# A change to a kernel

A Trainium2 kernel in Tile. Each change is traced through the code before it is run; then its result is given, and at the end why.

## The inputs

From the reference program:

~~~python
D_MODEL = 2048
BATCH = 1
SEQ = 256
DEPTH = 2
N_MEM = 256
GRID_W = 64
HEAD_DIM = 128
MIX_WIDTH = D_MODEL
MEM_HEADS = 4
MEM_WIDTH = MEM_HEADS * HEAD_DIM
TOK_WIDTH = MIX_WIDTH - MEM_WIDTH
CHUNK = 128
A_GROUPS = TOK_WIDTH // HEAD_DIM
A_GROUP_DIM = HEAD_DIM
Q_HEADS = TOK_WIDTH // HEAD_DIM
KV_HEADS = 4
Q_PER_KV = Q_HEADS // KV_HEADS
KV_WIDTH = KV_HEADS * HEAD_DIM
Q_BLOCK = 128
ROPE_THETA = 10000.0
ROPE_PAIRS = HEAD_DIM // 4
D_FF = ((8 * D_MODEL // 3 + 255) // 256) * 256
N_MIXERS = 2
N_A = (DEPTH + 1) // 2
N_B = DEPTH // 2
EPS = 1e-6
kernel_name = "hybrid_gmlp_axial_gqa_memory_encoder"
_drawn_inputs = setup_inputs
def setup_inputs(seed: int = 0) -> dict:
    key = jax.random.key(seed)
    ks = jax.random.split(key, 20)
    f32 = jnp.float32
    def nrm(k, shape, fan_in):
        return jax.random.normal(k, shape, f32) * (fan_in ** -0.5)
    def gain(k, shape):
        return 1.0 + 0.02 * jax.random.normal(k, shape, f32)
    return {
        "x": jax.random.normal(ks[0], (BATCH, SEQ, D_MODEL), f32),
        "mem": jax.random.normal(ks[1], (BATCH, N_MEM, D_MODEL), f32),
        "g_mix": gain(ks[2], (DEPTH, D_MODEL)),
        "g_ffn": gain(ks[3], (DEPTH, D_MODEL)),
        "w_in_a": nrm(ks[4], (N_A, D_MODEL, 2 * TOK_WIDTH + MEM_WIDTH), D_MODEL),
        "g_v_a": gain(ks[5], (N_A, TOK_WIDTH)),
        "w_spatial": nrm(ks[6], (N_A, A_GROUPS, CHUNK, CHUNK), CHUNK),
        "b_spatial": 0.02 * jax.random.normal(ks[7], (N_A, A_GROUPS, CHUNK), f32),
        "w_in_b": nrm(ks[8], (N_B, D_MODEL, TOK_WIDTH + 2 * KV_WIDTH + MEM_WIDTH), D_MODEL),
        "g_q_b": gain(ks[9], (N_B, HEAD_DIM)),
        "g_k_b": gain(ks[10], (N_B, HEAD_DIM)),
        "g_mem": gain(ks[11], (DEPTH, D_MODEL)),
        "w_mem_kv": nrm(ks[12], (DEPTH, D_MODEL, 2 * MEM_WIDTH), D_MODEL),
        "g_mq": gain(ks[13], (DEPTH, HEAD_DIM)),
        "g_mk": gain(ks[14], (DEPTH, HEAD_DIM)),
        "w_out": nrm(ks[15], (DEPTH, MIX_WIDTH, D_MODEL), MIX_WIDTH),
        "w_gate_up": nrm(ks[16], (DEPTH, D_MODEL, 2 * D_FF), D_MODEL),
        "w_down": nrm(ks[17], (DEPTH, D_FF, D_MODEL), D_FF),
    }
def setup_inputs(seed=0):
    import zlib
    import numpy as np
    out = dict(_drawn_inputs(seed))
    spreads = {}
    factors = {'g_mix': 3.162,
     'g_ffn': 3.025,
     'g_v_a': 4.681,
     'b_spatial': 4.845,
     'g_q_b': 8.0,
     'g_k_b': 8.0,
     'g_mem': 8.0,
     'g_mq': 8.0,
     'g_mk': 8.0}
    for name, (base, spread) in spreads.items():
        noise = np.random.default_rng([zlib.crc32(name.encode()), seed]).standard_normal(out[name].shape)
        drawn = base * np.exp(spread * noise) if base else spread * noise
        out[name] = __import__('jax').numpy.asarray(drawn.astype(out[name].dtype))
    for name, factor in factors.items():
        out[name] = (out[name] * factor).astype(out[name].dtype)
    return out
~~~

## The kernel

This version passes the check below.

~~~python
from contextlib import ExitStack
import numpy as np
import concourse.bass as bass
import concourse.tile as tile
from concourse import mybir
from concourse.masks import make_identity
from concourse._compat import with_exitstack
F32 = mybir.dt.float32
F32R = mybir.dt.float32r
U16 = mybir.dt.uint16
AF = mybir.ActivationFunctionType
ALU = mybir.AluOpType
AX = mybir.AxisListType
P = 128
D = 2048
S = 256
DEPTH = 2
HD = 128
TOK = 1536
MEMW = 512
DFF = 5632
GRID_W = 64
ROPE_THETA = 10000.0
EPS = 1e-6
NB = 512
NT = S // P
KD = D // P
KC2 = 2
KC4 = 4
MIX_TILES = 36
FFN_TILES = 26
W_TILES = 3
RAW_TILES = 4
KC3 = 3
COLUMNS = ("mix", "ffn", "mem")
class Parts:
    def __init__(self):
        self.ap, self.whole = {}, {}
    def put(self, kc, t, hi, lo):
        self.ap[kc, t] = (hi, lo)
    def get(self, kc, t):
        return self.ap[kc, t]
@with_exitstack
def encoder(ctx: ExitStack, tc: tile.TileContext, x, x_t, mem, mem_t, columns, w_in_a, g_v_a, spatial_t, w_in_b,
            g_q_b, g_k_b, w_mem_kv, g_mq, g_mk, w_out, w_gate_up, w_down, rope_c, rope_s, out):
    nc = tc.nc
    PS = bass.MemoryType.PSUM
    const = ctx.enter_context(tc.tile_pool(name="const", bufs=1))
    xp = ctx.enter_context(tc.tile_pool(name="xp", bufs=1))
    hp = ctx.enter_context(tc.tile_pool(name="hp", bufs=16))
    wp = ctx.enter_context(tc.tile_pool(name="wp", bufs=W_TILES))
    kp = ctx.enter_context(tc.tile_pool(name="kp", bufs=2))
    sp = ctx.enter_context(tc.tile_pool(name="sp", bufs=4))
    psa = ctx.enter_context(tc.tile_pool(name="psa", bufs=4, space=PS))
    room = {}
    uid = [0]
    def nm(s):
        uid[0] += 1
        return f"{s}_{uid[0]}"
    def big(dt=F32, shape=None):
        return room["p"].tile(shape or [P, NB], dt, tag="a", name=nm("a"))
    def small(n, long=False):
        return sp.tile([P, n], F32, tag=f"{'r' if long else 's'}{n}", name=nm(f"s{n}"), bufs=8 if long else 6)
    def open_rooms(scope, name, tiles, banks):
        room["p"] = scope.enter_context(tc.tile_pool(name=name, bufs=tiles, reuse_waits="tile"))
        room["m"] = scope.enter_context(tc.tile_pool(name=f"ps_{name}", bufs=4 // banks, space=PS))
        room["banks"] = banks
    def banks2():
        return room["m"].tile([P, 2, NB], F32, tag="m", name=nm("m"))
    def misc():
        if room["banks"] == 2:
            return banks2()[:, 0]
        return room["m"].tile([P, NB], F32, tag="m", name=nm("m"))
    def v4(a):
        return a.rearrange("p (c n) -> p c n", n=P)
    def bcast4(col):
        return col.unsqueeze(2).to_broadcast([P, 4, P])
    junk = kp.tile([P, 2 * P], F32, name="junk", bufs=1)
    clock = [0]
    queue = []
    def later(delay, fn):
        queue.append((clock[0] + delay, len(queue), fn))
    def tick():
        clock[0] += 1
        run_due(clock[0])
    def run_due(until):
        while True:
            due = sorted(q for q in queue if q is not None and q[0] <= until)
            if not due:
                return
            queue[due[0][1]] = None
            due[0][2]()
    def flush():
        run_due(1 << 30)
    ident = const.tile([P, P], F32, name="ident")
    make_identity(nc, ident)
    mhalf = const.tile([P, 8], F32, name="mhalf")
    nc.gpsimd.memset(mhalf, -0.5)
    X2 = [[xp.tile([P, 2, NB], F32, name=f"x_{t}_{i}") for i in range(2)] for t in range(NT)]
    X = [[X2[t][j // 2][:, j % 2] for j in range(4)] for t in range(NT)]
    def load_x(t, j):
        nc.sync.dma_start(X[t][j], x[0, t * P:(t + 1) * P, j * NB:(j + 1) * NB])
    cols = const.tile([P, len(COLUMNS) * 32 + 12], F32, name="cols")
    bcol = cols[:, len(COLUMNS) * 32:]
    def gslice(kind, l):
        at = 32 * COLUMNS.index(kind) + 16 * l
        return cols[:, at:at + 16]
    ghead, rope_t = {}, {}
    def held(tile, behind):
        nc.gpsimd.tensor_scalar(tile, behind, 1.0, 0.0, ALU.mult, ALU.add)
    def load_tables(l, behind=None):
        names = [(f"mq{l}", g_mq[l], True), (f"mk{l}", g_mk[l], False)]
        if l:
            names += [("q", g_q_b[0], True), ("k", g_k_b[0], False)]
            r = big()
            for i, (key, src) in enumerate((("c", rope_c), ("s", rope_s))):
                rope_t[key] = v4(r)[:, NT * i:NT * i + NT]
                nc.gpsimd.dma_start(rope_t[key], src.rearrange("(t p) d -> p t d", p=P))
        t = big()
        for i, (key, src, query) in enumerate(names):
            ghead[key] = t[:, i * P:(i + 1) * P]
            if behind is not None:
                held(ghead[key][:, :1], behind)
            nc.gpsimd.dma_start(ghead[key], src.partition_broadcast(P))
            if query:
                nc.gpsimd.tensor_scalar(ghead[key], ghead[key], HD ** -0.5, 0.0, ALU.mult, ALU.add)
    def rsqrt_mean(ss, n, width, r=None):
        m = small(n)
        nc.gpsimd.tensor_scalar(m, ss, 1.0 / width, EPS, ALU.mult, ALU.add)
        if r is None:
            r = small(n, long=True)
        nc.gpsimd.tensor_tensor(r, m, mhalf[:, :n], ALU.pow)
        return r
    def split(src, shape):
        hi = big(F32R, shape)
        lo = big(F32R, shape)
        nc.scalar.copy(hi, src)
        nc.vector.tensor_tensor(lo, src, hi.bitcast(F32), ALU.subtract)
        return hi, lo
    def matmul3(out, a, b, start, stop):
        nc.tensor.matmul(out, lhsT=a[0], rhs=b[0], start=start, stop=False)
        nc.tensor.matmul(out, lhsT=a[1], rhs=b[0], start=False, stop=False)
        nc.tensor.matmul(out, lhsT=a[0], rhs=b[1], start=False, stop=stop)
    def transpose4(src, dst):
        for c in range(4):
            nc.tensor.transpose(dst[:, c * P:(c + 1) * P], src[:, c * P:(c + 1) * P], ident)
    def turned(src, ticks, then, over=False):
        a, b = big(F32, [P, 4, P]), big(F32, [P, 4, P])
        planes, back = [i.bitcast(U16).rearrange("p c n -> p (c n)") for i in (a, b)]
        nc.scalar.copy(planes.rearrange("p (h n) -> p h n", h=2), src.bitcast(U16).rearrange("p (n h) -> p h n", h=2))
        nc.scalar.dma_start_transpose(back.rearrange("p (c n) -> p c n", n=P), planes)
        def finish():
            words = src.rearrange("p (c n) -> p c n", c=4) if over else a
            halves = (src.bitcast(U16) if over else planes).rearrange("p (n h) -> p n h", h=2)
            nc.scalar.copy(halves, back.rearrange("p (h n) -> p n h", h=2))
            then(words)
        later(ticks, finish)
    def square_sum(src, out):
        for i in range(2):
            nc.scalar.activation(junk, src[:, 2 * P * i:2 * P * (i + 1)], AF.Square, accum_out=out[:, i:i + 1])
    def norm_piece(src, t, j, g, parts, keep):
        tp = misc()
        transpose4(src, tp)
        gained(tp, t, j, g, parts, keep)
        return tp
    def kept(dt, shape):
        return hp.tile(shape, dt, tag="h", name=nm("h"))
    def gained(tp, t, j, g, parts, keep):
        hi = keep(F32R, [P, 4, P])
        lo = keep(F32R, [P, 4, P])
        for c in range(4):
            gc = g[:, 4 * j + c:4 * j + c + 1]
            nc.scalar.activation(hi[:, c, :], v4(tp)[:, c, :], AF.Copy, scale=gc)
            nc.vector.scalar_tensor_tensor(lo[:, c, :], v4(tp)[:, c, :], gc, hi[:, c, :].bitcast(F32), ALU.mult,
                                           ALU.subtract)
            parts.put(4 * j + c, t, hi[:, c, :], lo[:, c, :])
        parts.whole[j, t] = hi, lo
    def gained_pair(src, i, g, parts, keep):
        hi = keep(F32R, [P, 2, S])
        lo = keep(F32R, [P, 2, S])
        for c in range(2):
            gc = g[:, 2 * i + c:2 * i + c + 1]
            nc.scalar.activation(hi[:, c], src[:, c], AF.Copy, scale=gc)
            nc.vector.scalar_tensor_tensor(lo[:, c], src[:, c], gc, hi[:, c].bitcast(F32), ALU.mult, ALU.subtract)
            for t in range(NT):
                ts = slice(t * P, (t + 1) * P)
                parts.put(2 * i + c, t, hi[:, c, ts], lo[:, c, ts])
    class Norm:
        def __init__(self):
            self.ss = [small(8, long=True) for _ in range(NT)]
        def add(self, src, t, j):
            square_sum(src, self.ss[t][:, 2 * j:2 * j + 2])
        def finish(self, out=(None, None)):
            self.r = []
            for t in range(NT):
                tot = small(1)
                nc.vector.tensor_reduce(tot, self.ss[t], AX.X, ALU.add)
                self.r.append(rsqrt_mean(tot, 1, D, out[t]))
    def halves(raw, n, step=KC4):
        hi = wp.tile([P, KC4, NB], F32R, tag="whi", name=nm("whi"))[:, :n]
        lo = wp.tile([P, KC4, NB], F32R, tag="wlo", name=nm("wlo"))[:, :n]
        for c in range(0, n, step):
            cut = slice(c, min(c + step, n))
            nc.scalar.copy(hi[:, cut], raw[:, cut])
            nc.vector.tensor_tensor(lo[:, cut], raw[:, cut], hi[:, cut].bitcast(F32), ALU.subtract)
        return [(hi[:, c, :], lo[:, c, :]) for c in range(n)]
    class Linear:
        def __init__(self, parts, w, n0, nk=KD):
            self.parts, self.w, self.n0, self.left, self.first, self.raw = parts, w, n0, nk, True, {}
            self.acc = [psa.tile([P, NB], F32, tag="acc", name=nm("acc")) for _ in range(NT)]
        def fetch(self, k0, n, cuts=None, engine=nc.sync):
            if k0 not in self.raw:
                self.raw[k0] = wp.tile([P, KC4, NB], F32, tag="raw", name=nm("raw"), bufs=RAW_TILES)
            for c, m in cuts or [(0, n)]:
                src = self.w[(k0 + c) * P:(k0 + c + m) * P, self.n0:self.n0 + NB]
                engine.dma_start(self.raw[k0][:, c:c + m], src.rearrange("(c p) n -> p c n", p=P))
        def run(self, units, step=KC2):
            for k0, n in units:
                if k0 not in self.raw:
                    self.fetch(k0, n)
                raw = self.raw.pop(k0)
                parts = halves(raw[:, :n], n, step)
                for s in range(0, n, KC2):
                    m = min(KC2, n - s)
                    self.left -= m
                    for t in range(NT):
                        for c in range(m):
                            matmul3(self.acc[t], self.parts.get(k0 + s + c, t), parts[s + c],
                                    self.first and c == 0, self.left == 0 and c == m - 1)
                    self.first = False
                    tick()
            return self.acc
    kd = [(k, KC4) for k in range(0, KD, KC4)]
    def linear(parts, w, n0, units=kd, nk=KD):
        return Linear(parts, w, n0, nk).run(units)
    def activation_sums(a0, a1, apart=False):
        if apart:
            q = room["p"].tile([P, KC3, NB], F32, tag="T", name=nm("T"), bufs=2)[:, 0].rearrange("p (c n) -> p c n", n=P)
        else:
            q = big(F32, [P, 4, P])
        nc.vector.tensor_tensor(q[:, 0], a1[:, 0], a1[:, 1], ALU.subtract)
        nc.vector.tensor_tensor(q[:, 2], a1[:, 0], a0[:, 0], ALU.subtract)
        nc.vector.tensor_tensor(q[:, 1], a0[:, 0], q[:, 0], ALU.subtract)
        nc.vector.tensor_tensor(q[:, 3], a0[:, 1], q[:, 1], ALU.subtract)
        if apart:
            hi, lo = [kp.tile([P, 4, P], F32R, tag="sg", name=nm("sg"), bufs=2) for _ in range(2)]
            nc.scalar.copy(hi, q)
            nc.vector.tensor_tensor(lo, q, hi.bitcast(F32), ALU.subtract)
        else:
            hi, lo = split(q, [P, 4, P])
        return [(hi[:, i, :], lo[:, i, :]) for i in range(4)]
    class Columns(list):
        def __init__(self, whole):
            self.whole = whole
            super().__init__(whole[:, n] for n in range(2))
    class Pair:
        def __init__(self, parts, sums, w, na, nb, order, fast, into=None, onto=None):
            self.parts, self.sums, self.w, self.na, self.nb = parts, sums, w, na, nb
            self.into, self.onto = into, onto
            self.bank, self.two, self.part, self.ready = {}, {}, {}, {}
            self.order, self.fast = order, fast
            some = [i for i in order if i in fast]
            many = len(order) - len(some)
            self.of = {1: len(some), 5: len(some), 6: len(some), 7: len(some), 8: 2 * many}
            self.most = len(some) + 2 * many
            self.inmost = some[-1] if some else None
            self.out = into
        def run(self, follow=None):
            for n, i in enumerate(self.order):
                self.prepare(i)
                if n + 1 < len(self.order):
                    self.prepare(self.order[n + 1])
                elif follow:
                    follow.prepare(follow.order[0])
                (self.seven if i in self.fast else self.eight)(i, *self.ready.pop(i))
                if i == self.inmost:
                    self.inner()
        def prepare(self, i):
            if i in self.ready:
                return
            raw = self.fetch(i)
            self.ready[i] = (raw,)
            if i in self.fast:
                T = room["p"].tile([P, KC3, NB], F32, tag="T", name=nm("T"), bufs=2)
                w01 = raw[:, 0].unsqueeze(1).to_broadcast([P, 2, NB])
                nc.vector.tensor_tensor(T[:, :2], raw[:, 1:4:2], w01, ALU.add)
                nc.vector.tensor_tensor(raw[:, 0], T[:, 0], raw[:, 3], ALU.add)
                nc.vector.tensor_tensor(T[:, 2], raw[:, 0], raw[:, 2], ALU.add)
                self.ready[i] = raw, T
        def fetch(self, i):
            raw = wp.tile([P, KC4, NB], F32, tag="raw", name=nm("raw"), bufs=RAW_TILES)
            rows = slice(2 * i * P, (2 * i + 2) * P)
            for cut, n0 in ((slice(1, 3), self.na), (slice(0, 4, 3), self.nb)):
                nc.sync.dma_start(raw[:, cut], self.w[rows, n0:n0 + NB].rearrange("(c p) n -> p c n", p=P))
            return raw
        def add(self, name, a, b):
            if name not in self.bank:
                if name in (1, 5, 6, 7):
                    both = (1, 6) if name in (1, 6) else (5, 7)
                    self.two[both] = banks2()
                    self.bank.update({one: self.two[both][:, i] for i, one in enumerate(both)})
                else:
                    self.bank[name] = psa.tile([P, NB], F32, tag="acc", name=nm("acc"))
            self.part.setdefault(name, 0)
            self.part[name] += 1
            matmul3(self.bank[name], a, b, self.part[name] == 1, self.part[name] == self.of.get(name, self.most))
        def seven(self, i, raw, T):
            t2, w00, w10, w11 = halves(raw, KC4)
            t1, t3, t4 = halves(T, KC3)
            get, (q5, s2, q7, q3) = self.parts.get, self.sums[i]
            k0, k1 = 2 * i, 2 * i + 1
            inner = [(1, get(k0, 0), w00), (6, s2, t2), (5, q5, t1), (7, q7, t3)]
            outer = [(2, get(k1, 0), w10), (3, q3, w11), (4, get(k1, 1), t4)]
            if self.bank:
                inner, outer = inner[:2] + outer[:2], inner[2:] + outer[2:]
            for some in (inner, outer):
                for name, a, b in some:
                    self.add(name, a, b)
                tick()
        def eight(self, i, raw):
            done = i == self.order[-1]
            w01, w00, w10, w11 = halves(raw, 4)
            get, k0, k1 = self.parts.get, 2 * i, 2 * i + 1
            for t, names in ((0, (2, 3)), (1, (4, 8))):
                for name, pair in zip(names, ((w00, w10), (w01, w11))):
                    self.add(name, get(k0, t), pair[0])
                    self.add(name, get(k1, t), pair[1])
                if done:
                    self.outer(t)
                tick()
        def inner(self):
            b = self.bank
            E = room["p"].tile([P, 4, NB], F32, tag="e", name=nm("e"), bufs=1)
            nc.scalar.copy(E[:, 0], b[1])
            nc.vector.tensor_tensor(E[:, 3], b[6], E[:, 0], ALU.subtract)
            nc.vector.tensor_tensor(E[:, 1:3], self.two[5, 7], E[:, 3:].to_broadcast([P, 2, NB]), ALU.add)
            nc.vector.tensor_tensor(E[:, 3], b[5], E[:, 2], ALU.add)
            if self.into:
                for t in range(NT):
                    later(1 + t, lambda t=t: self.add_inner(E, t))
            self.whole = E
            self.out = self.into or [[E[:, 2 * t + n] for n in range(2)] for t in range(NT)]
        def add_inner(self, E, t):
            o = self.into[t]
            if t:
                nc.vector.tensor_tensor(o[0], o[0], E[:, 2], ALU.subtract)
                nc.vector.tensor_tensor(o[1], o[1], E[:, 3], ALU.add)
            else:
                nc.vector.tensor_tensor(o.whole, o.whole, E[:, :2], ALU.add)
        def outer(self, t):
            o = self.out
            for n, name in enumerate(((2, 3), (4, 8))[t]):
                op = ALU.subtract if name == 4 and not self.into else ALU.add
                nc.vector.tensor_tensor(o[t][n], self.bank[name], o[t][n], op)
            if self.onto:
                nc.gpsimd.dma_start(self.onto[t], self.whole[:, 2 * t:2 * t + 2], accum_op=ALU.add)
    def head_norm(acc, r, gain, rope=False):
        ss = small(8)
        for t in range(NT):
            for h in range(4):
                hs = slice(h * P, (h + 1) * P)
                nc.scalar.activation(junk[:, :P], acc[t][:, hs], AF.Square, scale=r[t],
                                     accum_out=ss[:, 4 * t + h:4 * t + h + 1])
        rh = rsqrt_mean(ss, 8, HD)
        res = []
        for t in range(NT):
            rr = small(4)
            nc.vector.tensor_scalar(rr, rh[:, 4 * t:4 * t + 4], r[t], None, ALU.mult)
            qn = big()
            for h in range(4):
                hs = slice(h * P, (h + 1) * P)
                nc.vector.scalar_tensor_tensor(qn[:, hs], acc[t][:, hs], rr[:, h:h + 1], gain, ALU.mult, ALU.mult)
            if rope:
                q5 = qn.rearrange("p (n a h e) -> p n a h e", a=2, h=2, e=32)
                t1 = big()
                nc.vector.tensor_tensor(v4(t1), v4(qn), rope_t["c"][:, t, :].unsqueeze(1).to_broadcast([P, 4, P]), ALU.mult)
                t2 = big()
                t25 = t2.rearrange("p (n a h e) -> p n a h e", a=2, h=2, e=32)
                rs4 = rope_t["s"][:, t, :].rearrange("p (a h e) -> p a h e", h=2, e=32)
                for h in range(2):
                    nc.vector.tensor_tensor(t25[:, :, :, h, :], q5[:, :, :, 1 - h, :],
                                            rs4[:, :, h, :].unsqueeze(1).to_broadcast([P, 4, 2, 32]), ALU.mult)
                nc.vector.tensor_tensor(t1, t1, t2, ALU.add)
                qn = t1
            res.append(qn)
        return res
    def heads_T(qn):
        hi = [big(F32R, [P, 2, S]) for _ in range(2)]
        lo = [big(F32R, [P, 2, S]) for _ in range(2)]
        for t in range(NT):
            ts = slice(t * P, (t + 1) * P)
            tp = misc()
            transpose4(qn[t], tp)
            for pr in range(2):
                src = v4(tp)[:, 2 * pr:2 * pr + 2, :]
                nc.scalar.copy(hi[pr][:, :, ts], src)
                nc.vector.tensor_tensor(lo[pr][:, :, ts], src, hi[pr][:, :, ts].bitcast(F32), ALU.subtract)
        return hi, lo
    def attend(qn, waits, keys, values, kv_of, kc0, parts, dma=False):
        st = {}
        def head(p, h):
            return p[0][h // 2][:, h % 2, :], p[1][h // 2][:, h % 2, :]
        def queries():
            st["qT"] = heads_T(qn)
        def scores(pr):
            for h in (2 * pr, 2 * pr + 1):
                kp_ = head(keys(), kv_of(h))
                qp_ = head(st["qT"], h)
                sc = misc()
                for t in range(NT):
                    ts = slice(t * P, (t + 1) * P)
                    matmul3(sc[:, t * S:(t + 1) * S], (qp_[0][:, ts], qp_[1][:, ts]), kp_, True, True)
                nmx = small(2)
                nc.vector.tensor_reduce(nmx, sc.rearrange("p (t k) -> p t k", t=NT), AX.X, ALU.max, negate=True)
                pe = big()
                sm = small(2)
                for t in range(NT):
                    nc.scalar.activation(pe[:, t * S:(t + 1) * S], sc[:, t * S:(t + 1) * S], AF.Exp,
                                         bias=nmx[:, t:t + 1], accum_out=sm[:, t:t + 1])
                rcp = small(2)
                nc.vector.reciprocal(rcp, sm)
                for t in range(NT):
                    nc.vector.tensor_scalar(pe[:, t * S:(t + 1) * S], pe[:, t * S:(t + 1) * S], rcp[:, t:t + 1], None,
                                            ALU.mult)
                st["p", h] = pe
        def turn(pr):
            for h in (2 * pr, 2 * pr + 1):
                pn = st["p", h]
                if dma:
                    def halves_of(whole, h=h):
                        hi, lo = split(whole.rearrange("p (t k) n -> p k t n", t=NT), [P, 2, NT, P])
                        st["t", h] = [a.rearrange("p k t n -> p (k t n)") for a in (hi, lo)]
                    turned(pn, 3, halves_of, True)
                    continue
                pt = misc()
                for t in range(NT):
                    for kc in range(2):
                        nc.tensor.transpose(pt[:, kc * S + t * P:kc * S + (t + 1) * P],
                                            pn[:, t * S + kc * P:t * S + (kc + 1) * P], ident)
                st["t", h] = split(pt, [P, NB])
        def weigh(pr):
            V = values()
            po = misc()
            for hh in range(2):
                h = 2 * pr + hh
                kv = kv_of(h)
                phi, plo = st["t", h]
                for kc in range(2):
                    vhi, vlo = V[kc]
                    vs, ks = slice(kv * P, (kv + 1) * P), slice(kc * S, (kc + 1) * S)
                    matmul3(po[:, hh * S:(hh + 1) * S], (vhi[:, vs], vlo[:, vs]), (phi[:, ks], plo[:, ks]),
                            kc == 0, kc == 1)
            hi, lo = split(po.rearrange("p (h s) -> p h s", h=2), [P, 2, S])
            for hh in range(2):
                for t in range(NT):
                    ts = slice(t * P, (t + 1) * P)
                    parts.put(kc0 + 2 * pr + hh, t, hi[:, hh, ts], lo[:, hh, ts])
        later(waits[0], queries)
        for wait, f in zip(waits[1:], (scores, turn, weigh)):
            for pr in range(2):
                later(wait + pr, lambda f=f, pr=pr: f(pr))
    def scaled(acc, r):
        res = []
        for t in range(NT):
            hi = big(F32R)
            lo = big(F32R)
            nc.scalar.activation(hi, acc[t], AF.Copy, scale=r[t])
            nc.vector.scalar_tensor_tensor(lo, acc[t], r[t], hi.bitcast(F32), ALU.mult, ALU.subtract)
            res.append((hi, lo))
        return res
    mem_r = [const.tile([P, 1], F32, name=f"mem_r{t}") for t in range(NT)]
    class Memory:
        def __init__(self, l):
            self.l, self.parts, self.r = l, Parts(), mem_r
            if l == 0:
                self.norm = Norm()
        def prep(self, delay, apart, behind=None):
            def load(i):
                m = big(shape=[P, 2, S])
                if behind:
                    held(m[:, 0, :1], behind.r[0])
                nc.gpsimd.dma_start(m, mem_t[:, 2 * i:2 * i + 2])
                later(3, lambda: gained_pair(m, i, gslice("mem", self.l), self.parts, big))
                if self.l == 0:
                    j, t = i // 2, i % 2
                    rows = big()
                    held(rows[:, :1], behind.r[0])
                    nc.gpsimd.dma_start(rows, mem[0, t * P:(t + 1) * P, j * NB:(j + 1) * NB])
                    later(3, lambda: squares(rows, j, t))
            def squares(rows, j, t):
                self.norm.add(rows, t, j)
                if (j, t) == (3, NT - 1):
                    self.norm.finish(self.r)
            for i in range(8):
                later(delay + apart * i, lambda i=i: load(i))
        def keys(self):
            acc = linear(self.parts, w_mem_kv[self.l], 0)
            kn = head_norm(acc, self.r, ghead[f"mk{self.l}"])
            def turn():
                self.kT = heads_T(kn)
            later(4, turn)
        def values(self):
            self.V = scaled(linear(self.parts, w_mem_kv[self.l], NB), self.r)
        def attend(self, acc, r, parts, waits, dma):
            attend(head_norm(acc, r, ghead[f"mq{self.l}"]), waits, lambda: self.kT, lambda: self.V, lambda h: h, TOK // P,
                   parts, dma)
    def add_residual(acc, j, norm, g, parts, dma):
        def turn(t):
            if dma:
                turned(X[t][j], 2, lambda a: gained(a.rearrange("p c n -> p (c n)"), t, j, g, parts, kept))
            else:
                norm_piece(X[t][j], t, j, g, parts, kept)
            norm.add(X[t][j], t, j)
            if j == 3 and t == NT - 1:
                norm.finish()
        for t in range(NT):
            if acc:
                nc.vector.tensor_tensor(X[t][j], acc[t], X[t][j], ALU.add)
            later(1 + t, lambda t=t: turn(t))
    def residual_turns(j, norm, g, parts):
        add_residual(None, j, norm, g, parts, j < 2)
    hT = Parts()
    norm = Norm()
    for l in range(DEPTH):
        scope = ExitStack()
        open_rooms(scope, f"mix{l}", MIX_TILES, 1)
        cat = Parts()
        m = Memory(l)
        if l == 0:
            w = w_in_a[0]
            v = [[None] * 3 for _ in range(NT)]
            sb = [[None] * 3 for _ in range(NT)]
            ssv = [small(6, long=True) for _ in range(NT)]
            rv = [None] * NT
            wsT = [None] * 3
            gv = [None] * 3
            def load_spatial(i):
                wsT[i] = big()
                nc.gpsimd.dma_start(v4(wsT[i]), spatial_t[i])
                gv[i] = big()
                nc.gpsimd.dma_start(gv[i], g_v_a[0, i * NB:(i + 1) * NB].partition_broadcast(P))
            def gate_rms(t):
                tot = small(1)
                nc.vector.tensor_reduce(tot, ssv[t], AX.X, ALU.add)
                rv[t] = rsqrt_mean(tot, 1, TOK)
                for c in range(3):
                    nc.vector.scalar_tensor_tensor(v[t][c], v[t][c], rv[t], gv[c], ALU.mult, ALU.mult)
            def gate(t, c):
                sps = misc()
                for g in range(4):
                    gs = slice(g * P, (g + 1) * P)
                    nc.tensor.matmul(sps[:, gs], lhsT=wsT[c][:, gs], rhs=v[t][c][:, gs], start=True, stop=True)
                sb[t][c] = v[t][c]
                nc.vector.tensor_tensor(v4(sb[t][c]), v4(sps), bcast4(bcol[:, 4 * c:4 * c + 4]), ALU.add)
            def turn_u(us, t, c):
                def parts(whole):
                    hi, lo = split(whole, [P, 4, P])
                    for i in range(4):
                        cat.put(4 * c + i, t, hi[:, i, :], lo[:, i, :])
                turned(us, 3, parts, True)
            def load_turned(i):
                turned_x[i] = big(shape=[P, 2, S])
                nc.sync.dma_start(turned_x[i], x_t[:, 2 * i:2 * i + 2])
            def first_piece(i):
                gained_pair(turned_x.pop(i), i, gslice("mix", 0), hT, kept)
            def first_squares(j):
                for t in range(NT):
                    norm.add(X[t][j], t, j)
            def warm_up(n):
                bank = misc()
                for _ in range(n):
                    nc.tensor.matmul(bank[:, :P], lhsT=ident, rhs=ident, start=True, stop=True)
            turned_x = {}
            lin = Linear(hT, w, TOK)
            nc.scalar.dma_start(cols, columns)
            load_turned(0)
            lin.fetch(0, KC4, [(0, 1)], nc.scalar)
            nc.scalar.activation(junk[:, :8], mhalf, AF.Square)
            warm_up(12)
            lin.fetch(0, KC4, [(1, 1)])
            load_turned(1)
            lin.fetch(0, KC4, [(2, 2)])
            for i in (2, 3):
                load_turned(i)
            lin.fetch(4, KC4, [(0, 2), (2, 2)])
            for i in (4, 5):
                load_turned(i)
            first_piece(0)
            first_piece(1)
            lin.run([(0, KC4)], 1)
            lin.fetch(8, KC4, [(0, 2), (2, 2)])
            for i in (6, 7):
                load_turned(i)
            for i in (2, 3):
                first_piece(i)
            lin.run([(4, KC4)])
            lin.fetch(12, KC4, [(0, 2), (2, 2)])
            for i in (4, 5):
                first_piece(i)
            lin.run([(8, KC4)])
            for i in (6, 7):
                first_piece(i)
            lin.run([(12, KC4)])
            acc = lin.acc
            for j in range(4):
                later(j, lambda j=j: [load_x(t, j) for t in range(NT)])
                later(2 + j, lambda j=j: first_squares(j))
            later(6, norm.finish)
            later(7, lambda: load_tables(0, norm.r[0]))
            m.prep(7, 2, norm)
            for i in range(3):
                later(10 + i, lambda i=i: load_spatial(i))
            def gated(c, acc):
                for t in range(NT):
                    v[t][c] = big()
                    nc.scalar.activation(v[t][c], acc[t], AF.Gelu, scale=norm.r[t])
                    square_sum(v[t][c], ssv[t][:, 2 * c:2 * c + 2])
            later(7, lambda: gated(0, acc))
            for c in (1, 2):
                gated(c, linear(hT, w, TOK + c * NB))
            for t in range(NT):
                gate_rms(t)
                for c in range(3):
                    later(3 + 3 * t + c, lambda t=t, c=c: gate(t, c))
            m.attend(linear(hT, w, 2 * TOK), norm.r, cat, (4, 13, 17, 26), True)
            m.keys()
            m.values()
            for c in range(3):
                acc = linear(hT, w, c * NB)
                for t in range(NT):
                    u = big()
                    nc.scalar.activation(u, acc[t], AF.Gelu, scale=norm.r[t])
                    nc.vector.tensor_tensor(u, u, sb[t][c], ALU.mult)
                    later(1 + t, lambda u=u, t=t, c=c: turn_u(u, t, c))
        else:
            w = w_in_b[0]
            own = {}
            load_tables(1)
            m.prep(20, 2)
            acc = linear(hT, w, TOK)
            kn = head_norm(acc, norm.r, ghead["k"], True)
            def turn_k(kn=kn):
                own["k"] = heads_T(kn)
            later(7, turn_k)
            own["v"] = scaled(linear(hT, w, TOK + MEMW), norm.r)
            for c in range(3):
                acc = linear(hT, w, c * NB)
                attend(head_norm(acc, norm.r, ghead["q"], True), (5, 6, 11, 14), lambda: own["k"], lambda: own["v"],
                       lambda h, c=c: (4 * c + h) // 3, 4 * c, cat)
            m.attend(linear(hT, w, TOK + 2 * MEMW), norm.r, cat, (4, 13, 18, 20), False)
            m.keys()
            m.values()
        hF = Parts()
        norm = Norm()
        units = kd if l else [(12, KC4), (0, KC4), (4, KC4), (8, KC4)]
        for j in range(4):
            acc = linear(cat, w_out[l], j * NB, units)
            add_residual(acc, j, norm, gslice("ffn", l), hF, j < 3)
        room.clear()
        scope.close()
        scope = ExitStack()
        open_rooms(scope, f"ffn{l}", FFN_TILES, 2)
        sums = {}
        fast = (0, 1, 2)
        def feature_sums(i):
            j, c = i // 2, 2 * (i % 2)
            whole = []
            for t in range(NT):
                hi, lo = hF.whole[j, t]
                a = big(F32, [P, 2, P])
                nc.vector.tensor_tensor(a, hi[:, c:c + 2].bitcast(F32), lo[:, c:c + 2].bitcast(F32), ALU.add)
                whole.append(a)
            sums[i] = activation_sums(*whole)
        for i in fast:
            later(2 + 2 * i, lambda i=i: feature_sums(i))
        hT = Parts()
        next_norm = Norm()
        for chunk in (range(0, 4), range(4, 8), range(8, 11)):
            aT, aS, half = Parts(), {}, {}
            last = chunk[-1] == 10
            quick = [2 * f + 1 for f in (chunk[:1 + l] if last else (*chunk[:2], chunk[-1]))]
            def turn_a(a, t, f, ticks, aT=aT, aS=aS, half=half, quick=quick, ends=chunk[-1]):
                turned(a, ticks, lambda whole: split_a(whole, t, f, aT, aS, half, quick, ends), True)
            def split_a(whole, t, f, aT, aS, half, quick, ends):
                i = 2 * f + 1
                if i in quick and f < ends:
                    half[i, t] = big(F32, [P, 2, P])
                    nc.scalar.copy(half[i, t], whole[:, 2:4])
                    if t == NT - 1:
                        aS[i] = activation_sums(half[i, 0], half[i, 1])
                hi, lo = split(whole, [P, 4, P])
                if i in quick and f == ends:
                    half[i, t] = whole[:, 2:4]
                    if t == NT - 1:
                        aS[i] = activation_sums(half[i, 0], half[i, 1], True)
                for i in range(4):
                    aT.put(4 * f + i, t, hi[:, i, :], lo[:, i, :])
            pairs = {}
            for f in chunk:
                order, some = ((3, 4, 5, 0, 6, 1, 7, 2), 2) if f == 0 else ((0, 3, 1, 4, 2, 5, 6, 7), 3)
                pairs[f] = Pair(hF, sums, w_gate_up[l], f * NB, DFF + f * NB, order, fast[:some])
            for f, g in pairs.items():
                g.run(pairs.get(f + 1))
                for t in range(NT):
                    a = kp.tile([P, NB], F32, tag="sg", name=nm("sg"), bufs=2)
                    nc.scalar.activation(a, g.out[t][0], AF.Silu, scale=norm.r[t])
                    nc.vector.scalar_tensor_tensor(a, g.out[t][1], norm.r[t], a, ALU.mult, ALU.mult)
                    wait, ticks = (3, 2) if f == chunk[-1] else (11, 3)
                    later(wait + t, lambda a=a, t=t, f=f, ticks=ticks: turn_a(a, t, f, ticks))
            every = [2 * f + c for f in chunk for c in range(2)]
            pairs = []
            for jj in range(2):
                some = quick if l or not last or not jj else []
                order = [i for i in every if i not in some]
                for n, i in enumerate(some):
                    order.insert(1 + n + jj if last else (0, 2, 4 + (not jj))[n], i)
                into = [Columns(X2[t][jj]) for t in range(NT)] if last else None
                onto = None if last else [X2[t][jj] for t in range(NT)]
                pairs.append(Pair(aT, aS, w_down[l], 2 * jj * NB, (2 * jj + 1) * NB, order, some, into, onto))
            for jj, g in enumerate(pairs):
                g.run(None if jj else pairs[1])
                for j in (2 * jj, 2 * jj + 1):
                    if last and l < DEPTH - 1:
                        residual_turns(j, next_norm, gslice("mix", l + 1), hT)
                    elif last:
                        for t in range(NT):
                            parts = 2 if j == 3 and t == NT - 1 else 1
                            for i in range(parts):
                                cs = slice(i * NB // parts, (i + 1) * NB // parts)
                                eng = nc.scalar if i else nc.sync
                                eng.dma_start(out[0, t * P:(t + 1) * P, j * NB + cs.start:j * NB + cs.stop],
                                              X[t][j][:, cs])
        norm = next_norm
        room.clear()
        scope.close()
    flush()
def rope_tables():
    n = HD // 4
    rows, cols = np.divmod(np.arange(S), GRID_W)
    freqs = np.float32(ROPE_THETA) ** (-np.arange(n, dtype=np.float32) / np.float32(n))
    ar = rows.astype(np.float32)[:, None] * freqs
    ac = cols.astype(np.float32)[:, None] * freqs
    c = np.concatenate([np.cos(ar), np.cos(ar), np.cos(ac), np.cos(ac)], axis=-1)
    s = np.concatenate([-np.sin(ar), np.sin(ar), -np.sin(ac), np.sin(ac)], axis=-1)
    return c.astype(np.float32), s.astype(np.float32)
_INS = ["x", "x_t", "mem", "mem_t", "columns", "w_in_a", "g_v_a", "spatial_t", "w_in_b", "g_q_b", "g_k_b", "w_mem_kv",
        "g_mq", "g_mk", "w_out", "w_gate_up", "w_down"]
def laid_out(inputs):
    given = {name: np.asarray(a) for name, a in inputs.items()}
    def turned(a):
        return a[0].T.reshape(KD, P, S).transpose(1, 0, 2)
    given["x_t"], given["mem_t"] = turned(given["x"]), turned(given["mem"])
    vectors = [given[f"g_{kind}"].reshape(2 * KD, P).T for kind in COLUMNS]
    given["columns"] = np.concatenate(vectors + [given["b_spatial"][0].T], axis=1)
    given["spatial_t"] = given["w_spatial"][0].reshape(3, 4, P, P).transpose(0, 3, 1, 2)
    return {name: np.ascontiguousarray(given[name]) for name in _INS}
def kernel(**inputs):
    import concourse.bacc as bacc
    from concourse.bass_utils import run_bass_kernel_spmd
    nc = bacc.Bacc("TRN2", target_bir_lowering=False, num_devices=1)
    given = laid_out(inputs)
    given["rope_c"], given["rope_s"] = rope_tables()
    arrays, args = {}, []
    for name, a in given.items():
        arrays[f"in_{name}"] = a
        args.append(nc.dram_tensor(f"in_{name}", a.shape, mybir.dt.from_np(a.dtype), kind="ExternalInput").ap())
    args.append(nc.dram_tensor("out_0", (1, S, D), F32, kind="ExternalOutput").ap())
    with tile.TileContext(nc, schedule_with_timeline_sim=True) as tc:
        encoder(tc, *args)
    res = run_bass_kernel_spmd(nc, [arrays], core_ids=[0])
    return res.results[0]["out_0"]
~~~

## The check

Each version is built for the chip and then run in the instruction-level simulator with its race detector on. The run must end, and the outputs must be finite and agree with the reference within bounds. A version can fail by a data race, a semaphore race, a deadlock, NaN or inf, wrong values, a read of memory that it has not written, or a refusal by the build. The simulator fills memory that was never written with NaN and refuses most reads of bytes that still belong to an earlier tile. Tile gives a tile its slot at its first write; tiles of one tag take their slots in the order in which the code first writes them, while other ready work may be reordered; a deadlock over slots is found when the kernel is built. The race detector takes semaphore waits and drains, with what follows from them, as order. Queue order serves between TensorE's matmuls and transposes, except in the row-tile case below; on another engine it does not order a compute instruction's write after an earlier compute instruction's read, whatever the distance. It also counts as data races, when nothing orders them, two engines on one PSUM bank and 32-partition quadrant, reads included; two matmuls from different row tiles of one tiling mode into one bank and quadrant; and two Pool instructions in which different Q7 cores both read or both write the same 16 partitions, the cores being counted from each operand's start partition. A wait on an engine's compute instruction covers its earlier compute instructions. Most reads of SBUF or PSUM bytes last written under another tensor's name are refused, padding included.

## Change 1, to the kernel above

~~~diff
--- before.py
+++ after.py
@@ -144,15 +144,15 @@
     def transpose4(src, dst):
         for c in range(4):
             nc.tensor.transpose(dst[:, c * P:(c + 1) * P], src[:, c * P:(c + 1) * P], ident)
-    def turned(src, ticks, then, over=False):
+    def turned(src, ticks, then, over=False, copy=nc.scalar.copy):
         a, b = big(F32, [P, 4, P]), big(F32, [P, 4, P])
         planes, back = [i.bitcast(U16).rearrange("p c n -> p (c n)") for i in (a, b)]
-        nc.scalar.copy(planes.rearrange("p (h n) -> p h n", h=2), src.bitcast(U16).rearrange("p (n h) -> p h n", h=2))
+        copy(planes.rearrange("p (h n) -> p h n", h=2), src.bitcast(U16).rearrange("p (n h) -> p h n", h=2))
         nc.scalar.dma_start_transpose(back.rearrange("p (c n) -> p c n", n=P), planes)
         def finish():
             words = src.rearrange("p (c n) -> p c n", c=4) if over else a
             halves = (src.bitcast(U16) if over else planes).rearrange("p (n h) -> p n h", h=2)
-            nc.scalar.copy(halves, back.rearrange("p (h n) -> p n h", h=2))
+            copy(halves, back.rearrange("p (h n) -> p n h", h=2))
             then(words)
         later(ticks, finish)
     def square_sum(src, out):
@@ -384,24 +384,31 @@
                 qn = t1
             res.append(qn)
         return res
-    def heads_T(qn):
-        hi = [big(F32R, [P, 2, S]) for _ in range(2)]
-        lo = [big(F32R, [P, 2, S]) for _ in range(2)]
-        for t in range(NT):
+    def heads_T(qn, dma=False):
+        hi, lo = [], []
+        def halves_of(t, whole):
+            if not t:
+                for some in (hi, lo):
+                    some.extend(big(F32R, [P, 2, S]) for _ in range(2))
             ts = slice(t * P, (t + 1) * P)
-            tp = misc()
-            transpose4(qn[t], tp)
             for pr in range(2):
-                src = v4(tp)[:, 2 * pr:2 * pr + 2, :]
+                src = whole[:, 2 * pr:2 * pr + 2, :]
                 nc.scalar.copy(hi[pr][:, :, ts], src)
                 nc.vector.tensor_tensor(lo[pr][:, :, ts], src, hi[pr][:, :, ts].bitcast(F32), ALU.subtract)
+        for t in range(NT):
+            if dma:
+                turned(qn[t], 3, lambda whole, t=t: halves_of(t, whole), True, nc.vector.tensor_copy)
+            else:
+                tp = misc()
+                transpose4(qn[t], tp)
+                halves_of(t, v4(tp))
         return hi, lo
-    def attend(qn, waits, keys, values, kv_of, kc0, parts, dma=False):
+    def attend(qn, waits, keys, values, kv_of, kc0, parts, dma=None, dma_heads=False):
         st = {}
         def head(p, h):
             return p[0][h // 2][:, h % 2, :], p[1][h // 2][:, h % 2, :]
         def queries():
-            st["qT"] = heads_T(qn)
+            st["qT"] = heads_T(qn, dma_heads)
         def scores(pr):
             for h in (2 * pr, 2 * pr + 1):
                 kp_ = head(keys(), kv_of(h))
@@ -430,7 +437,7 @@
                     def halves_of(whole, h=h):
                         hi, lo = split(whole.rearrange("p (t k) n -> p k t n", t=NT), [P, 2, NT, P])
                         st["t", h] = [a.rearrange("p k t n -> p (k t n)") for a in (hi, lo)]
-                    turned(pn, 3, halves_of, True)
+                    turned(pn, 3, halves_of, True, dma)
                     continue
                 pt = misc()
                 for t in range(NT):
@@ -622,7 +629,7 @@
                 gate_rms(t)
                 for c in range(3):
                     later(3 + 3 * t + c, lambda t=t, c=c: gate(t, c))
-            m.attend(linear(hT, w, 2 * TOK), norm.r, cat, (4, 13, 17, 26), True)
+            m.attend(linear(hT, w, 2 * TOK), norm.r, cat, (4, 13, 17, 26), nc.scalar.copy)
             m.keys()
             m.values()
             for c in range(3):
@@ -640,14 +647,15 @@
             acc = linear(hT, w, TOK)
             kn = head_norm(acc, norm.r, ghead["k"], True)
             def turn_k(kn=kn):
-                own["k"] = heads_T(kn)
+                own["k"] = heads_T(kn, True)
             later(7, turn_k)
             own["v"] = scaled(linear(hT, w, TOK + MEMW), norm.r)
             for c in range(3):
                 acc = linear(hT, w, c * NB)
-                attend(head_norm(acc, norm.r, ghead["q"], True), (5, 6, 11, 14), lambda: own["k"], lambda: own["v"],
-                       lambda h, c=c: (4 * c + h) // 3, 4 * c, cat)
-            m.attend(linear(hT, w, TOK + 2 * MEMW), norm.r, cat, (4, 13, 18, 20), False)
+                attend(head_norm(acc, norm.r, ghead["q"], True), ((4, 8, 13, 18), (4, 8, 13, 16), (5, 6, 11, 14))[c],
+                       lambda: own["k"], lambda: own["v"], lambda h, c=c: (4 * c + h) // 3, 4 * c, cat,
+                       None if c else nc.vector.tensor_copy, c < 2)
+            m.attend(linear(hT, w, TOK + 2 * MEMW), norm.r, cat, (4, 13, 18, 20), None)
             m.keys()
             m.values()
         hF = Parts()
~~~

### Trace

1. Hunks in order.
 - `turned` gains `copy`; it replaces both `nc.scalar.copy` calls. It touches two tag "a" tiles per call.
 - `heads_T(qn, dma)` either transposes on TensorE through a `misc()` bank, or calls `turned(qn[t], 3, ...)` and fills `hi`, `lo` three ticks later.
 - `attend` gains `dma_heads`; `dma` now carries the copy function or None.
 - Layer 0 passes `nc.scalar.copy`, so it is unchanged.
 - Layer 1: `turn_k` uses the DMA path. Waits become (4,8,13,18), (4,8,13,16), (5,6,11,14) for c=0,1,2. Only c=0 turns its probabilities by DMA; c=0 and c=1 turn their queries by DMA. The memory attention passes None.

2. Are the new operands legal and exact? `nc.vector.tensor_copy` moves U16 between SBUF tiles, `[P,2,512]` both ways or `[P,512,2]` both ways. The Trainium skill's VectorE page says the engine computes in fp32, with integers exact below 2^24. Every 16-bit word survives, with no PSUM write involved. All transposes still come from the scalar queue, so the skill's two-stream corruption warning is not met. Closed.

3. Are `hi` and `lo` filled before they are read? Count layer 1 ticks from 0, 8 per linear. K ends at 8, V at 16, c0 at 24, c1 at 32, c2 at 40, the memory query at 48, memory keys at 56, memory values at 64.
 - K: `turn_k` at 15, finish at 18; its first reader is at 32.
 - c0: queries 28, finish 31, scores 32 and 33, turn 37 and 38, finish 40 and 41, weigh 42 and 43.
 - c1: queries 36, finish 39, scores 40 and 41, turn 45 and 46, weigh 48 and 49.
 - c2: queries 45, scores 46 and 47, turn 51 and 52, weigh 54 and 55.
 The returned lists are extended in place, so `st["qT"]` and `own["k"]` see the tiles. `over=True` overwrites `qn[t]`, which has no other reader. Closed.

4. Do the 36 slots of tag "a" suffice? `MIX_TILES = 36` is unchanged, while lifetimes move. Long-lived tiles:
 - K 4, of which `hi[0]`, `lo[0]` serve kv 0 and 1. c1 uses kv 1,1,2,2 and c2 uses 2,3,3,3, so only 2 remain after c1's first pair.
 - V 4.
 - The rope tile, until head_norm c2 at 40; the gains tile, until 56.
 - Memory parts: `gained_pair` makes 2 at ticks 23, 25, ..., 37, 16 in all, held until `m.values()`.

5. First trip, tick 39: c1's finish writes four query tiles. Held: K 4, V 4, tables 2, memory 16, c0 probabilities 4, c1 `qn` 2, new 4: 36. The `back` tiles of c0's turns can be freed by their copies alone, which need no new slot and may be reordered. It fits exactly.

6. Middle trip, tick 40: `scores` of c1 (registered at 32) runs before c0's finish (registered at 37). head_norm c2 then wants `qn`, `t1`, `t2`. K 2, V 4, tables 2, memory 16, c0 probabilities 2, c1 probabilities 2, c0 turned heads 0 and 1 4: 32, plus 3 is 35. The second pair of c1 query tiles can be freed by its score matmuls, which find banks. Fits.

7. Ticks 41 to 43: c0's second finish needs K 2, V 4, gains 1, memory 16 (23), c1 probabilities 4, c2 `qn` 2, one old probability, and two heads' splits 4: 34, with heads 0 and 1 already read into a `po` bank. After both weighs `cat` holds 4. Fits.

8. Tick 45: c1 `turn(0)` leaves `st["t",0]` and `st["t",1]`, 4 tiles, read only by `weigh(0)` at 48. c2 `queries` then writes 4 tiles: 23 + cat 4 + 4 + 4 = 35. c1's remaining probabilities can drain through `pt` banks, and c2's `qn` through `tp` banks. Fits, one slot free.

9. Tick 46: which comes first? The queue sorts by (time, index). c1's `turn(1)` was registered at 32 and c2's `scores(0)` at 40, so the turn is first. The order of `misc()` tiles from here is pt2, pt3 (c1 heads 2 and 3), sc0, sc1 (c2, tick 46), sc2, sc3 (tick 47), po0 (c1 weigh, tick 48). Layer 1's mix room has `bufs=4 // banks` = 4 banks.

10. Run tick 46 with the most generous reordering. pt2, pt3, sc0, sc1 fill the four banks; c1's probabilities are all read, and c2's `hi[0]`, `lo[0]` are released by the score matmuls. Held: 23 + cat 4 + st of heads 0 and 1 4 + c2 `hi[1]`, `lo[1]` 2 = 33. `st["t", h] = split(pt, [P, NB])` for head 2 makes 35. pt2 is freed and sc2 takes its bank.

11. Head 3's split needs two more: `hi` is the 36th and `lo` the 37th. Can anything be released?
 - c2 `hi[1]`, `lo[1]` and K `hi[1]`, `lo[1]` wait for head 3's score matmuls into sc3. Banks hold pt3, sc0, sc1, sc2. pt3 waits for this very `lo`; sc0 to sc2 wait for `pe = big()`, first written after it.
 - `st` of heads 0 and 1 wait for po0, which is behind sc3.
 - V waits for the same weighs.
 - The 16 memory parts wait for `m.values()`. Its `acc` tiles need the banks of the memory query linear, freed only by head_norm at 48, which needs new tag "a" tiles. The earlier banks went to `m.keys()`.
 - `cat` waits for the output linears, the gains tile for head_norm at 48 and 56.
 Nothing is released: a cycle over slots and banks.

12. Does the same count refuse the old waits? There c1 turns at 43 and 44, giving st 8: 23 + 4 + 8 = 35. At 45 the banks are tp0, tp1, po0, and po0 frees 4 st tiles: 23 + 4 + 4 + 4 = 35. At 46 the order is po0, sc0, sc1, po1, four banks, so the remaining st tiles and half the query tiles drain. The old order stays within 36, so the method agrees with the passing version. The new difference is c1's turn and weigh moved two ticks later, across c2's queries and scores.

13. Remaining places: memory attention of layer 1 keeps its waits, and its last `cat.put` at 69 precedes the read of k0=12 after tick 70. Race orders come from tile accesses, and no hand-made wait was touched.

14. Weighing: operands, values and fill times close. The fault is the slot count in steps 10 and 11, 37 tiles against 36 with all four `misc` banks held. It stands under any reordering that keeps first-write order, though it is over by only one tile. Forecast: the build finds a deadlock over slots in layer 1's mixer.

Verdict before the run: it deadlocks (chance of passing: 22 in 100).

### Result

The version deadlocked.

~~~text
DeadlockException: Deadlock detected!
Tile m_1537_9124 (needed by I-9125, InstMatmult from kernel.py::141) is waiting for a slot of tag 'm' of pool 'ps_mix1' (bufs=4); all of that tag's slots are held by m_1516_9044, m_1519_9053, m_1524_9070, m_1532_9107.
Tile a_1518_9050 (needed by I-9052, InstTensorTensor from kernel.py::138) is waiting for a slot of tag 'a' of pool 'mix1' (bufs=36); all of that tag's slots are held by a_1243_7660, a_1305_8054, a_1306_8055, a_1307_8058, a_1308_8059, a_1315_8098, a_1317_8100, a_1329_8198, a_1330_8199, a_1348_8279, a_1349_8280, a_1354_8319, a_1355_8320, a_1364_8367, a_1365_8368, a_1370_8407, a_1371_8408, a_1413_8570, a_1414_8571, a_1419_8610, a_1420_8611, a_1432_8664, a_1433_8665, a_1490_8910, a_1491_8911, a_1496_8947, a_1497_8948, a_1502_8988, a_1503_8989, a_1505_8997, a_1506_8998, a_1509_9007, a_1511_9009, a_ [cut]
Tile acc_1600_9463 (needed by I-9473, InstMatmult from kernel.py::141) is waiting for a slot of tag 'acc' of pool 'psa' (bufs=4); all of that tag's slots are held by acc_1470_8819, acc_1471_8820, acc_1552_9197, acc_1553_9198.
Tile whi_1638_9653 (needed by I-9655, InstTensorCopy from kernel.py::204) is waiting for a slot of tag 'whi' of pool 'wp' (bufs=3); all of that tag's slots are held by whi_1603_9467, whi_1606_9499, whi_1615_9553.
Tile raw_1675_9861 (needed by I-9862, InstDMACopy from kernel.py::216) is waiting for a slot of tag 'raw' of pool 'wp' (bufs=4); all of that tag's slots are held by raw_1637_9651, raw_1648_9695, raw_1657_9745, raw_1669_9812.
If the tiles on a line above must be live at the same time, raise bufs= for their tag or give some of them another tag.
  line 776, in kernel: with tile.TileContext(nc, schedule_with_timeline_sim=True) as tc:
~~~

## Trying a fix

Steps 10 and 11 found it: `a_1518` is head 3's `lo`, the 37th tile against `bufs=36`, beside `m_1516` as pt3. `m_1519`, `m_1524` and `m_1532` are sc0 to sc2, and `m_1537` is sc3. The repair must turn and weigh c1 earlier, as step 12 counts.

~~~diff
--- before.py
+++ after.py
@@ -653,5 +653,5 @@
             for c in range(3):
                 acc = linear(hT, w, c * NB)
-                attend(head_norm(acc, norm.r, ghead["q"], True), ((4, 8, 13, 18), (4, 8, 13, 16), (5, 6, 11, 14))[c],
+                attend(head_norm(acc, norm.r, ghead["q"], True), ((4, 8, 13, 18), (4, 8, 11, 14), (5, 6, 11, 14))[c],
                        lambda: own["k"], lambda: own["v"], lambda h, c=c: (4 * c + h) // 3, 4 * c, cat,
                        None if c else nc.vector.tensor_copy, c < 2)
~~~

c1 turns at 43 and 44 and weighs at 46 and 47, after its scores at 40 and 41. At 44, 23 held tiles, `cat` 4 and eight splits make 35, once tp0 and tp1 have read c2's `qn`. At 46, po0, sc0, sc1 and po1 fit four banks, so slots drain. The new risk is tick 43, where c0's last weigh meets c1's first turn: 33 tiles, peaking at 35. A fault hidden behind the deadlock, such as wrong values, remains possible. Chance of passing: 85 in 100.

The patched version passed the check.

The pass confirms that c=1's earlier turn and weigh cure the slot cycle; the patched version was not run on a chip. It adds no wait and no slot, and keeps the DMA turns, giving up the two extra ticks before c=1's turn and weigh. "The repair must turn and weigh c1 earlier" is too strong: c=2's waits are another place to restore the order, untested. The counts at 43 and 44 were not printed by the run.

## Why change 1 failed

A tile that waits for a slot is placed only after enough earlier holders have had their last use, and the readers here need PSUM banks that are granted in first-write order. Slots and banks therefore have to be counted together; the slot and first-write rules given with the check decide it. Before the change, c=1's `weigh(0)` fell on tick 46 and was registered before c=2's `scores(0)`, so `po0` took its bank ahead of every `sc` tile of c=2.

On a chip. The build stops while the instructions are being ordered, so no program exists and nothing reaches a chip.

The trace in hindsight. Steps 9 to 11 decided it, and the message bears out their bank order and count. One count falls short: step 6 adds only three tiles for c=2's `head_norm`, but during its second pass the first pass's `t1` is also live, so the peak is 36, not 35, which still fits. Step 12 leaves out c=2's two `qn` tiles at tick 44. Its 35 is reached once the `tp0` and `tp1` transposes have read them, which the free banks allow. Steps 5 to 8 assumed favourable reordering; the build got past those points. The patched version returns c=1's turn and weigh to the ticks that step 12 recounts, and its pass agrees with that step's conclusion. The trace named no second fault, and the run showed none.

To carry over. When deferred waits in a Tile kernel are moved, list the first-write order of the PSUM tiles across overlapping attention groups. Check that the step which releases SBUF tiles gets its bank before later groups fill them all, and count the shared tag's live tiles at that point.
